# A change to a kernel

A Trainium2 kernel in raw Bass. Each change is traced through the code before it is run; then its result is given, and at the end why.

## The inputs

From the reference program:

~~~python
D_MODEL = 1024
BATCH = 1
SEQ = 256
DEPTH = 2
N_MIXERS = 2
N_A = (DEPTH + 1) // 2
N_B = DEPTH // 2
LRU_WIDTH = D_MODEL
N_LRU_BLOCKS = 4
LRU_BLOCK = LRU_WIDTH // N_LRU_BLOCKS
CONV_WIDTH = 4
LRU_C = 8.0
A_MIN = 0.9
A_MAX = 0.999
HEAD_DIM = 64
N_HEADS = D_MODEL // HEAD_DIM
Q_BLOCK = 128
D_FF = int(math.ceil(8 * D_MODEL / 3 / 256)) * 256
RMS_EPS = 1e-6
DEPTH_2 = 1
MOBA_HEADS = 8
MOBA_HEAD_DIM = 64
MOBA_BLOCK = 256
MOBA_TOPK = 3
MOBA_Q_CHUNK = 64
DIFF_HEADS = 4
DIFF_HEAD_DIM = 64
ATTN_Q_BLOCK = 128
ROPE_THETA = 10000.0
N_GROUPS = 4
EXPERTS_PER_GROUP = 8
N_EXPERTS = N_GROUPS * EXPERTS_PER_GROUP
EXPERT_TOPK = 2
D_EXPERT = 512
NORM_EPS = 1e-6
NEG_INF = -1e30
MOBA_WIDTH = MOBA_HEADS * MOBA_HEAD_DIM
DIFF_QK_WIDTH = DIFF_HEADS * 2 * DIFF_HEAD_DIM
DIFF_V_WIDTH = DIFF_HEADS * 2 * DIFF_HEAD_DIM
_SEGMENTS = (MOBA_WIDTH, MOBA_WIDTH, MOBA_WIDTH, DIFF_QK_WIDTH, DIFF_QK_WIDTH, DIFF_V_WIDTH, D_MODEL, D_MODEL)
IN_WIDTH = sum(_SEGMENTS)
def setup_inputs(seed=0):
    out = dict(first_inputs(seed))
    for name, value in second_inputs(seed + 1).items():
        if name != "x":
            out[name + "_2"] = value
    return out
def setup_inputs(seed=0):
    import zlib
    import numpy as np
    out = dict(_drawn_inputs(seed))
    spreads = {}
    factors = {'lru_gate_b': 8.0,
     'b_ada_2': 3.224,
     'norm1_g_2': 8.0,
     'lambda_q1_2': 8.0,
     'lambda_k1_2': 8.0,
     'lambda_k2_2': 8.0,
     'diff_subln_g_2': 8.0,
     'norm2_g_2': 5.242,
     'b_group_2': 7.684,
     'b_expert_2': 8.0,
     'final_g_2': 2.949}
    for name, (base, spread) in spreads.items():
        noise = np.random.default_rng([zlib.crc32(name.encode()), seed]).standard_normal(out[name].shape)
        drawn = base * np.exp(spread * noise) if base else spread * noise
        out[name] = jnp.asarray(drawn.astype(out[name].dtype))
    for name, factor in factors.items():
        out[name] = (out[name] * factor).astype(out[name].dtype)
    return out
~~~

## The kernel

This version passes the check below. Parts that the changes do not touch are left out, as marked.

~~~python
from contextlib import ExitStack
import numpy as np
import concourse.bass as bass
from concourse import mybir
F32 = mybir.dt.float32
F32R = mybir.dt.float32r
I32 = mybir.dt.int32
ALU = mybir.AluOpType
ACT = mybir.ActivationFunctionType
AX_X = mybir.AxisListType.X
P = 128
SEQ = 256
D = 1024
KC = D // P
TC = SEQ // P
# ... lines 16 to 22 left out
EC = D_EXP // P
SLOTS = 2 * SEQ
# ... lines 25 to 27 left out
EPS = 1e-6
# ... lines 29 to 32 left out
C_ID, C_AFTER, C_BEFORE, C_ONES, C_ROT, C_STICK, C_NEG = 0, 128, 256, 384, 512, 640, 1024
C_IOTA = 1408
N_CONST = C_IOTA + GRP
R_MIX, R_FFN, R_BIN, R_CW, R_CB, R_GB, R_LAM, R_BOUT, R_FIN1, N_ROWS_A = 0, 16, 32, 48, 80, 88, 104, 112, 120, 128
R_N1, R_N2, R_FIN, R_ADA, R_SUB, R_C, N_ROWS_B = 0, 8, 16, 24, 72, 73, 81
UNITS = ([f"rec{i}" for i in range(2)] + [f"gb{i}" for i in range(2)] + ["gates"] + [f"lo{i}" for i in range(2)]
         + [f"ffn0_{i}" for i in range(FFN_STEPS)]
         + ["q0", "q1", "k0", "k1", "v0", "v1", "wo0", "wo1"]
         + [f"ffn1_{i}" for i in range(FFN_STEPS)]
         + ["qm", "km", "vm", "qd", "kd", "vd", "gm0", "gm1", "gd0", "gd1", "pm", "pd", "out0", "out1"])
UNIT = 4096
FFN_UNIT = 6144
RING_A = 3 * UNIT
MATRIX = 4096
PART_PAIRS = ((0, 0), (1, 0), (0, 1))
UNIT_NO = {n: i for i, n in enumerate(UNITS)}
TILES = ([f"rec{i}" for i in range(4)] + [f"gb{i}" for i in range(4)] + [f"gate{n}_{g}" for n in range(4) for g in range(2)]
         + [f"q{i}" for i in range(4)] + [f"k{i}" for i in range(4)] + [f"v{i}" for i in range(4)]
         + ["qm0", "qm1", "km0", "km1", "vm0", "vm1", "qd0", "qd1", "kd0", "kd1", "vd0", "vd1"]
         + [f"rot{i}" for i in range(8)]
# ... lines 53 to 56 left out
LAST_TILE = {"rec0": "rec1", "rec1": "rec3", "gb0": "gb1", "gb1": "gb3", "gates": "gate3_1", "q0": "q1", "q1": "q3", "k0": "k1",
             "k1": "k3", "v0": "v1", "v1": "v3", "qm": "qm1", "km": "km1", "vm": "vm1", "qd": "qd1", "kd": "kd1", "vd": "vd1",
# ... lines 59 to 69 left out
    before = []
# ... lines 71 to 74 left out
def program(nc, a, ys, out):
    places, unit_before = ring_places()
    with ExitStack() as ctx:
# ... lines 78 to 84 left out
        xT = sb("xT", [P, KC, SEQ])
# ... lines 86 to 90 left out
        rstd = sb("rstd", [P, SEQ])
        ada = sb("ada", [P, 48])
# ... lines 93 to 96 left out
        ps = ctx.enter_context(nc.psum_tensor("ps", [P, 8, 512], F32))
        ident = cst[:, C_ID:C_ID + P]
        after = cst[:, C_AFTER:C_AFTER + P]
        before = cst[:, C_BEFORE:C_BEFORE + P]
        ones = cst[:, C_ONES:C_ONES + P]
# ... lines 102 to 109 left out
        hT = fm(0)
        WORK = 2048
        rec = flat(WORK, KC * (SEQ + 3)).rearrange("p (k t) -> p k t", k=KC)
# ... lines 113 to 126 left out
        qm, km = fm(WORK, 4), fm(WORK + 1024, 4)
# ... lines 128 to 154 left out
        def col(row, table=0):
            i = row + (N_ROWS_A if table else 0)
            return cols[:, i:i + 1]
# ... lines 158 to 171 left out
        x_ready = sem("x_ready")
        sq_done, sum_done, ms_done, root_done = (sem(n) for n in ("sq_done", "sum_done", "ms_done", "root_done"))
        h_part, h_ready = sem("h_part"), sem("h_ready")
# ... lines 175 to 200 left out
        u_hi, u_lo, d_hi, d_lo = ([sem(f"{n}{h}") for h in range(2)] for n in ("u_hi", "u_lo", "d_hi", "d_lo"))
# ... lines 202 to 210 left out
        def unit_view(name):
            at, _ = places[UNIT_NO[name]]
            v = ring_a[:, at:at + UNIT]
            if name == "gates":
                return v.rearrange("p (g n c d) -> p g n c d", g=2, n=4, c=2)
            if name[:2] in ("lo", "wo", "pm", "pd") or name[:3] == "out":
                return v.rearrange("p (k f) -> p k f", k=4)
            return v.rearrange("p (k f) -> p k f", k=KC)
# ... lines 219 to 275 left out
        u_place, d_place = kf(ring_a[:, 0:MATRIX], KC), kf(ring_a[:, MATRIX:2 * MATRIX], EC)
        u_part = [kf(parts[:, i * MATRIX:(i + 1) * MATRIX], KC) for i in range(2)]
        d_part = [kf(parts[:, (2 + i) * MATRIX:(3 + i) * MATRIX], EC) for i in range(2)]
# ... lines 279 to 286 left out
        def load_matrix(eng, dst, w, e, done):
            eng.dma_start(dst, a[w][0, bass.ds(e, 1)].rearrange("e (k p) f -> p (e k) f", p=P)).then_inc(done, 16)
        block = ctx.enter_context(nc.Block())
        @block.sync
        def _(sp):
            sp.dma_start(xtok, a["x"][0].rearrange("(c p) f -> p c f", p=P)).then_inc(xtok_in, 16)
            def load_unit(name):
                n = UNIT_NO[name]
                if unit_before[n]:
                    wait_used(sp, unit_before[n])
                s, _ = load_count[name]
                dst = unit_view(name)
# ... lines 299 to 304 left out
                sp.dma_start(dst, unit_source(name)).then_inc(a_loaded[s], 16)
            def load_ffn(layer, i, slot, free=None):
                g, u, dn = ffn_views(slot)
                if free is not None:
                    sp.wait_ge(fu_lo, free)
                w_in, w_out = a["ffn_w_in"][layer], a["ffn_w_out"][layer]
                sp.dma_start(g, w_in[:, bass.ds(i * FFN_COLS, FFN_COLS)].rearrange("(k p) n -> p k n", p=P)).then_inc(fi_loaded[slot], 16)
                sp.dma_start(u, w_in[:, bass.ds(i * FFN_COLS + D_FF, FFN_COLS)].rearrange("(k p) n -> p k n", p=P)).then_inc(fi_loaded[slot], 16)
                if free is not None:
                    sp.wait_ge(fd_lo, free)
                sp.dma_start(dn, w_out[bass.ds(i * FFN_COLS, FFN_COLS), :].rearrange("(k p) n -> p k n", p=P)).then_inc(fo_loaded[slot], 16)
            def load_ffn_layer(layer):
                for i in range(2):
                    wait_used(sp, unit_before[UNIT_NO[f"ffn{layer}_{i}"]])
                    load_ffn(layer, i, i)
                gu = layer * FFN_STEPS + 1
                with sp.Fori(0, (FFN_STEPS - 3) // 2) as j:
# ... lines 322 to 324 left out
            for name in UNITS:
# ... lines 326 to 329 left out
                load_unit(name)
                if name in ("wo1", "qm"):
# ... lines 332 to 338 stand in the diff
            load_matrix(sp, d_place, "w_down_2", 0, d_loaded)
            def store_window(q, count, slots):
                for h in range(2):
                    sp.wait_ge(y_ev[q][h], count + 2 - q)
                sp.dma_start(ys[slots, :], yE).then_inc(y_stored[q], 16)
            def store_expert(e):
                start = start_of(sp, e)
                n_more, before_more = more_windows(sp, e)
                store_window(0, e, window(start, 0))
                with sp.If(n_more > 0), sp.Fori(0, n_more) as w:
                    store_window(1, before_more + w, window(start, w + 1))
# ... lines 350 to 355 stand in the diff
            with sp.Fori(0, N_EXP // 2 - 1) as j:
                for s in range(2):
# ... lines 358 to 360 left out
                    sp.wait_ge(g_used, e + 1)
                    load_matrix(sp, g_place[s], "w_gate_2", e + 2, g_loaded[s])
# ... lines 363 to 365 left out
            sp.wait_ge(y_stored[0], 16 * N_EXP + 16)
            sp.wait_ge(g_used, N_EXP)
            sp.dma_start(ystok, ys[0:SLOTS, :].rearrange("(s p) f -> p s f", p=P)).then_inc(ystok_in, 16)
            sp.wait_ge(fin_ev, 4)
            sp.dma_start(out[0].rearrange("(c p) f -> p c f", p=P), otok).then_inc(stored, 16)
            sp.wait_ge(stored, 16)
        @block.gpsimd
        def _(pool):
            rows = [
# ... lines 375 to 382 left out
                (rows_a, R_FIN1, a["final_norm"].rearrange("(k p) -> k p", p=P)),
# ... lines 384 to 391 left out
            for dst, r, src in rows:
                pool.dma_start(dst[r:r + src.shape[0], :], src).then_inc(rows_in, 16)
# ... lines 394 to 397 left out
            for u in range(12):
                if u >= 2:
                    pool.wait_ge(ada_used, u - 1)
                dst = ring_b[:, (u % 2) * UNIT:(u % 2 + 1) * UNIT].rearrange("p (k f) -> p k f", k=KC)
                pool.dma_start(dst, a["w_ada_2"][0][:, u * 512:(u + 1) * 512].rearrange("(k p) n -> p k n", p=P)).then_inc(ada_loaded[u % 2], 16)
# ... lines 403 to 409 stand in the diff
            pool.wait_ge(gather_ev, KC + 1)
            pool.wait_ge(combT_ev, 2)
            pool.wait_ge(info_ready, 1)
            def rows_of(q, slots):
# ... lines 414 to 416 left out
                nc.gpsimd.tensor_tensor(xp[1], xw, xp[0].bitcast(F32), ALU.subtract).then_inc(xp_ready[q], 1)
            with pool.Fori(0, N_EXP) as e:
                start = start_of(pool, e)
# ... lines 420 to 425 stand in the diff
                    pool.wait_ge(y_stored[1], 16 * (before_more + w) + 16)
        @block.scalar
        def _(act):
            n_chain = [0]
            def link(ins):
                n_chain[0] += 1
# ... lines 432 to 447 stand in the diff
            lam = cols[:, R_LAM:R_LAM + 8]
            act.wait_ge(setup_ev, 2)
# ... lines 450 to 452 left out
            nc.scalar.activation(small[:, 272:280], small[:, 272:280], ACT.Ln, bias=1.0).then_inc(sp8_ready, 1)
# ... lines 454 to 456 left out
            for i in range(4):
                wait_tile(act, f"rec{i}")
                for d in range(2):
                    m = 2 * i + d
                    ins = nc.scalar.activation(rec[:, m, 3:], bank(f"rec{i}")[:, d * 256:(d + 1) * 256], ACT.Identity, bias=col(R_BIN + 8 + m))
                ins.then_inc(evac_sem(f"rec{i}"), 1)
            for i in range(4):
                wait_tile(act, f"gb{i}")
                for d in range(2):
                    m = 2 * i + d
                    ins = nc.scalar.activation(gl[:, m], bank(f"gb{i}")[:, d * 256:(d + 1) * 256], ACT.Gelu_apprx_tanh, bias=col(R_BIN + m))
                ins.then_inc(evac_sem(f"gb{i}"), 1)
            for n in range(4):
                for g in range(2):
                    name = f"gate{n}_{g}"
                    wait_tile(act, name)
                    for d in range(2):
                        m = 2 * n + d
                        dst = (hT, ib)[g][:, m]
# ... lines 476 to 494 left out
            def ffn_norm(n, layer):
# ... lines 496 to 498 left out
                for k in range(KC):
                    act.wait_ge(h_part, KC * layer + k + 1)
                    nc.scalar.activation(h_part_of[0][:, k], hT[:, k], ACT.Copy).then_inc(fh_hi, 1)
# ... lines 502 to 532 left out
            def soft(h):
# ... lines 534 to 539 left out
                nc.scalar.activation(sk_e[b], sk_e[b], ACT.Ln, bias=1.0).then_inc(soft_done, 1)
# ... lines 541 to 543 left out
            def o_copy(c):
                act.wait_ge(o_done, 2 * c + 2)
                nc.scalar.activation(hT[:, c], ps[:, 4 + c % 2, 0:256], ACT.Copy).then_inc(o_evac, 1)
# ... lines 547 to 586 left out
            def av_copy(u):
                act.wait_ge(av_done, u + 1)
                dst = qm[:, u // 2] if u < 8 else qd[:, u - 8]
                nc.scalar.activation(dst, ps[:, 7, 0:256], ACT.Copy).then_inc(av_evac, 1)
            def gate(name, dst):
                wait_tile(act, name)
                nc.scalar.activation(dst, bank(name), ACT.Sigmoid).then_inc(evac_sem(name), 1)
# ... lines 594 to 608 left out
            nc.scalar.activation(fm(0, 4), qd, ACT.Square).then_inc(osq_done, 1)
# ... lines 610 to 614 left out
            for c in range(TC):
                act.wait_ge(gmax_done, 1)
                ins = nc.scalar.activation(small[:, 100 + 4 * c:104 + 4 * c], small[:, 36 * c:36 * c + 4], ACT.Exp,
                                           bias=small[:, 96 + c:97 + c], accum_out=small[:, 110 + c:111 + c])
# ... lines 619 to 637 left out
            def expert(e):
                nc.scalar.activation(small[:, 264:265], small[:, 256:257], ACT.Silu)
                act.wait_ge(u_loaded, 16 * e + 16)
                for h in range(2):
                    cols_h = slice(h * 256, (h + 1) * 256)
                    nc.scalar.activation(u_part[0][:, :, cols_h], u_place[:, :, cols_h], ACT.Copy).then_inc(u_hi[h], 1)
                act.wait_ge(d_loaded, 16 * e + 16)
                for h in range(2):
                    nc.scalar.activation(d_part[0][:, 2 * h:2 * h + 2], d_place[:, 2 * h:2 * h + 2], ACT.Copy).then_inc(d_hi[h], 1)
# ... lines 647 to 654 left out
            nc.scalar.nop().then_inc(y_ev[0][0], 1)
            nc.scalar.nop().then_inc(y_stored[0], 16)
# ... lines 657 to 664 left out
        def _(dve):
            n_chain = [0]
            def link(ins):
# ... lines 668 to 688 stand in the diff
            nc.vector.tensor_copy(cols[:, N_ROWS_A:], ps[:, 5, 0:N_ROWS_B]).then_inc(setup_ev, 1)
            dve.wait_ge(setup_ev, 2)
            nc.vector.memset(rec[:, :, 0:3], 0.0).then_inc(pad_zero, 1)
            norm_scale(0, lambda k: col(R_MIX + k), h_ready)
            dve.wait_ge(sp8_ready, 1)
            link(nc.vector.tensor_scalar(small[:, 280:288], cols[:, R_LAM:R_LAM + 8], -1.0, 0.0, ALU.mult, ALU.max))
            link(nc.vector.tensor_tensor(small[:, 280:288], small[:, 280:288], small[:, 272:280], ALU.add))
            link(nc.vector.tensor_scalar(small[:, 280:288], small[:, 280:288], 8.0, None, ALU.mult))
            nc.vector.tensor_scalar(small[:, 288:296], small[:, 280:288], -1.0, None, ALU.mult).then_inc(sp8_ready, 1)
            for hf in range(2):
                ms = range(HALF * hf, HALF * hf + HALF)
                wait_evac(dve, f"rec{2 * hf}")
                wait_evac(dve, f"rec{2 * hf + 1}")
                for m in ms:
                    ins = nc.vector.tensor_scalar(cv[:, m], rec[:, m, 3:3 + SEQ], col(R_CW + 24 + m), col(R_CB + m), ALU.mult, ALU.add)
                link(ins)
                for j in range(3):
                    for m in ms:
                        ins = nc.vector.scalar_tensor_tensor(out=cv[:, m], in0=rec[:, m, j:j + SEQ], scalar=col(R_CW + 8 * j + m),
                                                             in1=cv[:, m], op0=ALU.mult, op1=ALU.add)
# ... lines 709 to 711 left out
            for hf in range(2):
                hs = slice(HALF * hf, HALF * hf + HALF)
# ... lines 714 to 719 left out
                link(nc.vector.tensor_scalar(cv[:, hs], tb[:, hs], 1.0, None, ALU.add))
# ... lines 721 to 723 left out
            for hf in range(2):
                hs = slice(HALF * hf, HALF * hf + HALF)
                dve.wait_ge(mult_done, hf + 1)
                link(nc.vector.tensor_tensor(ib[:, hs], ib[:, hs], tb[:, hs], ALU.mult))
                for m in range(HALF * hf, HALF * hf + HALF):
                    ins = nc.vector.tensor_tensor_scan(cv[:, m], hT[:, m], ib[:, m], 0.0, ALU.mult, ALU.add)
                link(ins)
                for m in range(HALF * hf, HALF * hf + HALF):
                    nc.vector.tensor_tensor(gl[:, m], gl[:, m], cv[:, m], ALU.mult).then_inc(y_done, 1)
            wait_used(dve, "lo1")
# ... lines 734 to 745 stand in the diff
            def split_g(slot, n):
                subtract(fg_part[1], ffn_views(slot)[0], fg_part[0], fg_hi, n + 1, fg_lo)
            def split_u(slot, n):
                subtract(fu_part[1], ffn_views(slot)[1], fu_part[0], fu_hi, n + 1, fu_lo)
            def ffn_norm(n, layer, gains):
                split_g(0, layer * FFN_STEPS)
# ... lines 752 to 758 stand in the diff
                def step(s, n, following=True):
                    if following:
# ... lines 761 to 765 left out
                    subtract(hid_part[s][1], hid[:, s], hid_part[s][0], ffn_hid_hi, n + 1, ffn_hid_lo)
                    if following:
                        split_u(1 - s, n + 1)
                    subtract(fd_part[1], ffn_views(s)[2], fd_part[0], fd_hi, n + 1, fd_lo)
# ... lines 770 to 775 left out
            ffn_norm(1, 0, lambda k: col(R_FFN + k))
            ffn(0)
            add_residual(f"ffn0_{FFN_STEPS - 1}")
            norm_scale(2, lambda k: col(R_MIX + KC + k), h_ready)
# ... lines 780 to 793 left out
            link(nc.vector.tensor_tensor(ada[:], ps[:, 6, 0:48], cols[:, N_ROWS_A + R_ADA:N_ROWS_A + R_ADA + 48], ALU.add))
            link(nc.vector.scalar_tensor_tensor(out=gain[:, 0], in0=ada[:, 8:16], scalar=1.0, in1=cols[:, N_ROWS_A + R_N1:N_ROWS_A + R_N1 + 8],
                                                op0=ALU.add, op1=ALU.mult))
            nc.vector.scalar_tensor_tensor(out=gain[:, 1], in0=ada[:, 32:40], scalar=1.0, in1=cols[:, N_ROWS_A + R_N2:N_ROWS_A + R_N2 + 8],
                                           op0=ALU.add, op1=ALU.mult).then_inc(mod_ready, 1)
            def soft_mask(h):
# ... lines 800 to 805 left out
                link(nc.vector.tensor_tensor(sk_p[b], sk_p[b], sk_e[b], ALU.add))
                link(nc.vector.scalar_tensor_tensor(out=sk_t[b], in0=ps[:, b, 0:384], scalar=SCALE, in1=sk_p[b], op0=ALU.mult, op1=ALU.subtract))
                nc.vector.tensor_tensor(sk_p[b], sk_p[b], stick, ALU.mult).then_inc(spm_done, 1)
            def argument(h):
                b = h % 2
                dve.wait_ge(suf_done, h + 1)
                nc.vector.tensor_tensor(sk_t[b], sk_t[b], ps[:, 2 + b, 0:384], ALU.subtract).then_inc(arg_done, 1)
# ... lines 813 to 816 left out
                argument(h)
            add_residual("wo1")
# ... lines 819 to 825 stand in the diff
                link(nc.vector.tensor_tensor(small[:, 2 * i * HD:(2 * i + 1) * HD], small[:, 2 * i * HD:(2 * i + 1) * HD],
                                             small[:, (2 * i + 1) * HD:(2 * i + 2) * HD], ALU.mult))
                ins = nc.vector.reduce_sum(small[:, 298 + i:299 + i], small[:, 2 * i * HD:(2 * i + 1) * HD], AX_X)
                ins.then_inc(mod_ready, 1)
            norm_scale(5, lambda k: gain[:, 0, k:k + 1])
            dve.wait_ge(rope_in, 16)
            for i, (nm, x) in enumerate((("qm", qm), ("km", km), ("qd", qd), ("kd", kd))):
                for d in range(2):
# ... lines 834 to 843 left out
                    ins = nc.vector.tensor_tensor(xx, t3, u3, ALU.add)
# ... lines 845 to 847 left out
            link(nc.vector.tensor_tensor(small[:, 302:303], small[:, 300:301], small[:, 301:302], ALU.subtract))
            link(nc.vector.tensor_scalar(small[:, 302:303], small[:, 302:303], LAM_INIT, None, ALU.add))
# ... lines 850 to 891 left out
            link(nc.vector.tensor_scalar(flat(0, 1024), ps[:, 4:6, :].rearrange("p b n -> p (b n)"), 1.0 / P, EPS, ALU.mult, ALU.add))
            nc.vector.nop().then_inc(oms_done, 1)
            dve.wait_ge(oroot_done, 1)
            link(nc.vector.reciprocal(flat(0, 1024), flat(0, 1024)))
            link(nc.vector.tensor_scalar(small[:, 303:304], col(R_SUB, 1), 1.0 - LAM_INIT, None, ALU.mult))
# ... lines 897 to 903 left out
            for i in range(4):
# ... lines 905 to 910 left out
                nc.vector.tensor_tensor(gm[:, 2 * i:2 * i + 2], gm[:, 2 * i:2 * i + 2], g2, ALU.add).then_inc(merged_ready, 1)
            def gated_residual(at, bank0):
# ... lines 913 to 919 stand in the diff
            dve.wait_ge(logit_done, 1)
            def sm(lo, n=1):
# ... lines 922 to 928 left out
            both(lambda c: V.tensor_tensor(sm(LG + 36 * c, 36), ps[:, 4, 36 * c:36 * c + 36], bias36[:], ALU.add))
# ... lines 930 to 933 left out
            def first_max(src, n, top, dst, tmp):
                both(lambda c: V.tensor_scalar(sm(dst(c), n), sm(src(c), n), sm(top(c)), -64.0, ALU.is_equal, ALU.mult))
                both(lambda c: V.tensor_tensor(sm(dst(c), n), sm(dst(c), n), iota8[:, 0:n], ALU.add))
                both(lambda c: V.tensor_reduce(sm(tmp + c), sm(dst(c), n), AX_X, ALU.min))
                both(lambda c: V.tensor_scalar(sm(dst(c), n), sm(dst(c), n), sm(tmp + c), None, ALU.is_equal))
            first_max(lambda c: LG + 36 * c, 4, lambda c: 94 + c, lambda c: OHG + 4 * c, 116)
            both(lambda c: V.tensor_scalar(sm(EM + 8 * c, 8), sm(LG + 36 * c + 4, 8), sm(OHG + 4 * c), None, ALU.mult))
            for g in range(1, N_GRP):
                both(lambda c: V.scalar_tensor_tensor(out=sm(EM + 8 * c, 8), in0=sm(LG + 36 * c + 4 + 8 * g, 8), scalar=sm(OHG + 4 * c + g),
                                                      in1=sm(EM + 8 * c, 8), op0=ALU.mult, op1=ALU.add))
            both(lambda c: V.reduce_max(sm(118 + c), sm(EM + 8 * c, 8), AX_X))
            first_max(lambda c: EM + 8 * c, 8, lambda c: 118 + c, lambda c: 136 + 8 * c, 116)
            both(lambda c: V.scalar_tensor_tensor(out=sm(EM + 8 * c, 8), in0=sm(136 + 8 * c, 8), scalar=-3e38, in1=sm(EM + 8 * c, 8),
                                                  op0=ALU.mult, op1=ALU.add))
# ... lines 948 to 963 left out
            V.tensor_tensor(sm(320, 64), sm(O1, 64), sm(O2, 64), ALU.add).then_inc(mask_ready, 1)
# ... lines 965 to 978 left out
            V.nop().then_inc(pick_ready, 1)
# ... lines 980 to 983 left out
            V.nop().then_inc(comb_ready, 1)
            link(V.tensor_scalar(sm(96, 32), sm(32, 32), float(WIN), None, ALU.is_gt))
            for w in range(2, SEQ // WIN):
                link(V.scalar_tensor_tensor(out=sm(96, 32), in0=sm(32, 32), scalar=float(w * WIN), in1=sm(96, 32), op0=ALU.is_gt, op1=ALU.add))
            link(V.tensor_tensor_scan(sm(128, 32), cst[:, C_ONES:C_ONES + 32], sm(96, 32), 0.0, ALU.mult, ALU.add))
            link(V.tensor_tensor(sm(128, 32), sm(128, 32), sm(96, 32), ALU.subtract))
# ... lines 990 to 994 left out
            V.nop().then_inc(gather_ev, 1)
            dve.wait_ge(info_ready, 1)
            dve.wait_ge(combT_ev, 2)
            V.nop().then_inc(y_ev[0][1], 1)
            def dve_window(q, count, e):
                for h in range(2):
# ... lines 1001 to 1008 left out
                    V.tensor_tensor(hidT[1][:, 2 * h:2 * h + 2], turned, hidT[0][:, 2 * h:2 * h + 2].bitcast(F32), ALU.subtract).then_inc(hidT_lo[q][h], 1)
# ... lines 1010 to 1012 left out
            with dve.Fori(0, N_EXP) as e:
                for h in range(2):
# ... lines 1015 to 1024 stand in the diff
                    dve_window(1, before_more + w, e)
                    dve.wait_ge(y_stored[1], 16 * (before_more + w) + 16)
            dve.wait_ge(y2_done, 1)
            gated_residual(40, 0)
            norm_scale(7, lambda k: col(R_FIN + k, 1), h_ready)
        @block.tensor
# ... lines 1031 to 1038 stand in the diff
                t = TILE_NO[name]
# ... lines 1040 to 1049 stand in the diff
                b = start_tile(name)
                for k in range(KC):
                    ins = mm(b, x[:, k, c * P:(c + 1) * P], w[:, k], start=(k == 0), stop=(k == KC - 1))
                ins.then_inc(tile_done, 1)
            def accumulate(w, kn, k_first, rhs, first, last):
                for k in range(kn):
                    r = rhs(k_first + k)
                    for f in range(KC):
                        ins = mm(ps[:, 4 + f // 2, (f % 2) * 256:(f % 2 + 1) * 256], w[:, k, f * P:(f + 1) * P], r,
                                 start=(first and k == 0 and f % 2 == 0), stop=(last and k == kn - 1), skip_group_check=True)
# ... lines 1060 to 1065 left out
                        ins = nc.tensor.transpose(ps[:, q, d * 256 + c * P:d * 256 + (c + 1) * P], xtok[:, c, (2 * q + d) * P:(2 * q + d + 1) * P], ident)
                ins.then_inc(setup_pe, 1)
            pe.wait_ge(rows_in, 16 * 15)
# ... lines 1069 to 1081 stand in the diff
                if n % 2 == 0:
                    pe.wait_ge(conv_done, n // 2 + 1)
                for g in range(2):
                    b = start_tile(f"gate{n}_{g}")
                    for d in range(2):
                        for c in range(2):
                            ins = mm(b[:, d * 256:(d + 1) * 256], w[:, g, n, c, d * P:(d + 1) * P], cv[:, 2 * n + c], start=(c == 0), stop=(c == 1))
                    ins.then_inc(tile_done, 1)
            for u in range(2):
                wait_unit(pe, f"lo{u}")
                for k in range(4):
                    pe.wait_ge(y_done, 4 * u + k + 1)
                    ins = accumulate(unit_view(f"lo{u}")[:, k:k + 1], 1, 4 * u + k, lambda k: gl[:, k], u == 0 and k == 0, u == 1 and k == 3)
                ins.then_inc(unit_summed, 1)
            def ffn(layer):
                base = layer * FFN_STEPS
                def half(w, b, wait_rows):
                    for d in range(2):
                        for k in range(KC):
                            if wait_rows and d == 0:
                                pe.wait_ge(fh_lo, KC * layer + k + 1)
                            for i, (px, pw) in enumerate(PART_PAIRS):
                                ins = mm(ps[:, b, d * 256:(d + 1) * 256], w[pw][:, k, d * P:(d + 1) * P], h_part_of[px][:, k],
# ... lines 1105 to 1111 left out
                def down(slot, step, first=False, last=False):
                    pe.wait_ge(fd_lo, step + 1)
                    pe.wait_ge(ffn_hid_lo, step + 1)
                    for i, (px, pw) in enumerate(PART_PAIRS):
                        ins = accumulate(fd_part[pw], 2, 0, lambda k: hid_part[slot][px][:, k * 256:(k + 1) * 256], first and i == 0, last and i == 2)
# ... lines 1117 to 1125 left out
                gate_up(0, base + FFN_STEPS - 1)
                down(1, base + FFN_STEPS - 2)
                down(0, base + FFN_STEPS - 1, last=True)
# ... lines 1129 to 1135 stand in the diff
                    ins = mm(ps[:, 6, 4 * u + j:4 * u + j + 1], ada_acc[:, u % 2, j * P:(j + 1) * P], ones[:, 0:1], start=True, stop=True)
                ins.then_inc(ada_psum, 1)
            n_ada = 0
            for nm in ("q", "k"):
# ... lines 1140 to 1146 stand in the diff
                wait_unit(pe, f"v{u}")
                for c in range(TC):
                    token_major(f"v{2 * u + c}", unit_view(f"v{u}"), hT, c)
# ... lines 1150 to 1153 left out
            def scores(h):
# ... lines 1155 to 1158 left out
                mm(b[:, 0:256], k[:, 0:P], q, start=True, stop=True)
                mm(b[:, 256:384], k[:, P:], q[:, P:], start=True, stop=True).then_inc(z_done, 1)
            def suffix(h):
# ... lines 1162 to 1165 left out
                mm(b[:, 0:384], after, sk_p[h % 2], start=True, stop=False, skip_group_check=True)
                mm(b[:, 128:256], ones, sk_p[h % 2][:, 256:384], start=False, stop=True, skip_group_check=True).then_inc(suf_done, 1)
            def values(h):
# ... lines 1169 to 1173 left out
                mm(b[:, 0:256], vtok[:, 0, h * HD:(h + 1) * HD], sk_e[h % 2][:, 0:256], start=True, stop=False, skip_group_check=True)
                mm(b[:, 128:256], vtok[:, 1, h * HD:(h + 1) * HD], sk_e[h % 2][:, 256:384], start=False, stop=True, skip_group_check=True).then_inc(o_done, 1)
# ... lines 1176 to 1185 left out
            for u in range(2):
                wait_unit(pe, f"wo{u}")
                ins = accumulate(unit_view(f"wo{u}"), 4, 4 * u, lambda k: hT[:, k], u == 0, u == 1)
                ins.then_inc(unit_summed, 1)
            norm_sums(3)
# ... lines 1191 to 1204 stand in the diff
                    b = start_tile(f"rot{2 * i + d}")
                    for kk in range(2):
                        ins = mm(b[:, kk * 256:(kk + 1) * 256], rot, x[:, 2 * d + kk], start=True, stop=True)
                    ins.then_inc(tile_done, 1)
            def softmax_scores(s):
                q, k = (qm, km) if s < 8 else (qd, kd)
# ... lines 1211 to 1214 left out
                mm(b[:, 0:128], q[lo:lo + HD, c, 0:P], k[lo:lo + HD, c, 0:P], start=True, stop=True)
                mm(b[:, 128:384], q[lo:lo + HD, c, P:], k[lo:lo + HD, c, :], start=True, stop=True).then_inc(s_done, 1)
# ... lines 1217 to 1222 left out
            def gate_tile(nm, i):
                if i % 2 == 0:
                    wait_unit(pe, f"{nm}{i // 2}")
                product_pair(f"{nm}{i}", unit_view(f"{nm}{i // 2}"), 2 * (i % 2), KC, hT)
# ... lines 1227 to 1229 left out
            for u in range(12):
# ... lines 1231 to 1253 left out
                mm(b[:, 0:256], v0, pt[:, 0:256], start=True, stop=False, skip_group_check=True)
                mm(b[:, 128:256], v1, pt[:, 256:384], start=False, stop=True, skip_group_check=True).then_inc(av_done, 1)
            pe.wait_ge(osq_done, 1)
            for i in range(4):
                ins = mm(ps[:, 4 + i // 2, (i % 2) * 256:(i % 2 + 1) * 256], ones, fm(0, 4)[:, i], start=True, stop=True)
            ins.then_inc(osum_done, 1)
            wait_unit(pe, "pm")
            for i in range(4):
                product_pair(f"ym{i}", unit_view("pm"), 2 * i, 4, qm)
            pe.wait_ge(on_ready, 1)
            wait_unit(pe, "pd")
            for i in range(4):
                product_pair(f"yd{i}", unit_view("pd"), 2 * i, 4, qd)
            for u in range(2):
                wait_unit(pe, f"out{u}")
                pe.wait_ge(merged_ready, 2 * u + 2)
# ... lines 1270 to 1279 stand in the diff
                for j in range(4):
                    ins = nc.tensor.transpose(ps[:, q, j * P:(j + 1) * P], hT[:, 4 * (q % 2) + j, (q // 2) * P:(q // 2 + 1) * P], ident)
# ... lines 1282 to 1284 left out
            mm(ps[:, 5, 0:32], before, m0, start=True, stop=True)
            mm(ps[:, 5, 32:64], ones, m0, start=True, stop=False)
            mm(ps[:, 5, 32:64], before, m1, start=False, stop=True)
            mm(ps[:, 5, 64:96], ones, m0, start=True, stop=False)
            mm(ps[:, 5, 64:96], ones, m1, start=False, stop=True).then_inc(pos_done, 1)
# ... lines 1290 to 1292 left out
            for k in range(KC):
                if k >= 4:
                    pe.wait_ge(gather_ev, k - 3)
                for c in range(TC):
                    ins = mm(ps[:, k % 4, :], h2tok[:, c, k * P:(k + 1) * P], pick[:, c], start=(c == 0), stop=(c == TC - 1))
# ... lines 1298 to 1307 left out
            def pe_window(q, count, e, wg, load):
# ... lines 1309 to 1334 left out
                pe.wait_ge(d_lo[0], e + 1)
# ... lines 1336 to 1343 left out
                pe.wait_ge(d_lo[1], e + 1)
# ... lines 1345 to 1355 left out
            nc.tensor.nop().then_inc(up_done[0][1], 1)
# ... lines 1357 to 1360 left out
            for f in range(KC):
                for s in range(SC):
# ... lines 1363 to 1371 stand in the diff
    i = np.arange(P)
    table = np.zeros((P, N_CONST), np.float32)
# ... lines 1374 to 1384 left out
    table[:, C_STICK:C_STICK + 384] = np.concatenate([strict, np.ones((P, P)), strict], axis=1)
# ... lines 1386 to 1389 left out
    ang = (inv[:, None] * np.arange(SEQ, dtype=np.float32)[None, :]).astype(np.float32)
# ... lines 1391 to 1413 left out
~~~

## The check

Each version is built for the chip and then run in the instruction-level simulator with its race detector on. The run must end, and the outputs must be finite and agree with the reference within bounds. A version can fail by a data race, a semaphore race, a deadlock, NaN or inf, wrong values, a read of memory that it has not written, or a refusal by the build. The simulator fills memory that was never written with NaN and refuses most reads of bytes that still belong to an earlier tile.

## Change 1, to the kernel above

~~~diff
--- before.py
+++ after.py
@@ -332,7 +332,7 @@
                     sp.wait_ge(ada_used, 12)
                     load_matrix(sp, g_place[name == "qm"], "w_gate_2", int(name == "qm"), g_loaded[name == "qm"])
                 if name == "kd":
-                    sp.wait_ge(h_ready, 4)
+                    sp.wait_ge(h_ready, 4 * KC)
                     sp.dma_start(rope, a["rope"]).then_inc(rope_in, 16)
             wait_used(sp, "out1")
             load_matrix(sp, u_place, "w_up_2", 0, u_loaded)
@@ -350,6 +350,7 @@
             def load_after(e):
                 sp.wait_ge(u_lo[1], e + 1)
                 load_matrix(sp, u_place, "w_up_2", e + 1, u_loaded)
+                sp.wait_ge(d_lo[0], e + 1)
                 sp.wait_ge(d_lo[1], e + 1)
                 load_matrix(sp, d_place, "w_down_2", e + 1, d_loaded)
             sp.wait_ge(info_ready, 1)
@@ -403,7 +404,7 @@
             for h in range(HEADS):
                 pool.wait_ge(w_exp, h + 1)
                 nc.gpsimd.tensor_tensor(sk_e[h % 2], sk_e[h % 2], stick, ALU.mult).then_inc(w_done, 1)
-            pool.wait_ge(x_ready, 7)
+            pool.wait_ge(x_ready, 4 * 7)
             pool.dma_start(w_route[:, :, 0:N_GRP], a["w_group_2"][0].rearrange("(k p) n -> p k n", p=P)).then_inc(route_in, 16)
             pool.dma_start(w_route[:, :, N_GRP:], a["w_expert_2"][0].rearrange("(k p) n -> p k n", p=P)).then_inc(route_in, 16)
             pool.dma_start(slot_no, a["slot_numbers"]).then_inc(slotno_in, 16)
@@ -420,6 +421,8 @@
                 n_more, before_more = more_windows(pool, e)
                 pool.wait_ge(up_done[0][1], e + 1)
                 rows_of(0, window(start, 0))
+                pool.wait_ge(d_hi[1], e + 1)
+                nc.gpsimd.tensor_tensor(d_part[1][:, 2:4], d_place[:, 2:4], d_part[0][:, 2:4].bitcast(F32), ALU.subtract).then_inc(d_lo[1], 1)
                 with pool.If(n_more > 0), pool.Fori(0, n_more) as w:
                     pool.wait_ge(up_done[0][1], e + 2)
                     rows_of(1, window(start, w + 1))
@@ -432,16 +435,16 @@
                 ins.then_inc(act_ch, 1)
                 act.wait_ge(act_ch, n_chain[0])
             def norm_square(n):
-                act.wait_ge(x_ready, n + 1)
-                nc.scalar.activation(hT, xT[:], ACT.Square).then_inc(sq_done, 1)
+                for b in range(4):
+                    act.wait_ge(x_ready, 4 * n + b + 1)
+                    nc.scalar.activation(hT[:, 2 * b:2 * b + 2], xT[:, 2 * b:2 * b + 2], ACT.Square).then_inc(sq_done, 1)
             def norm_root(n):
                 act.wait_ge(ms_done, n + 1)
                 nc.scalar.activation(rstd[:], rstd[:], ACT.Sqrt).then_inc(root_done, 1)
             def norm_shift(n, shift):
                 for k in range(KC):
                     act.wait_ge(h_part, KC * (n - 3) + k + 1)
-                    ins = nc.scalar.activation(hT[:, k], hT[:, k], ACT.Identity, bias=ada[:, shift + k:shift + k + 1])
-                ins.then_inc(h_ready, 1)
+                    nc.scalar.activation(hT[:, k], hT[:, k], ACT.Identity, bias=ada[:, shift + k:shift + k + 1]).then_inc(h_ready, 1)
             def copy_pair(name, dst, func=ACT.Copy):
                 wait_tile(act, name)
                 nc.scalar.activation(dst, bank(name), func).then_inc(evac_sem(name), 1)
@@ -668,21 +671,20 @@
                 n_chain[0] += 1
                 ins.then_inc(dve_ch, 1)
                 dve.wait_ge(dve_ch, n_chain[0])
-            def norm_scale(n, gains, last=None, dst=hT):
+            def norm_scale(n, gains, done=h_part):
+                dst = xT if done is x_ready else hT
                 dve.wait_ge(sum_done, n + 1)
                 nc.vector.tensor_scalar(rstd[:], ps[:, 7, 0:SEQ], 1.0 / D, EPS, ALU.mult, ALU.add).then_inc(ms_done, 1)
                 dve.wait_ge(root_done, n + 1)
                 link(nc.vector.reciprocal(rstd[:], rstd[:]))
                 for k in range(KC):
                     ins = nc.vector.scalar_tensor_tensor(out=dst[:, k], in0=xT[:, k], scalar=gains(k), in1=rstd[:], op0=ALU.mult, op1=ALU.mult)
-                    if last is None:
-                        ins.then_inc(h_part, 1)
-                if last is not None:
-                    ins.then_inc(last, 1)
+                    if done is not x_ready or k % 2 == 1:
+                        ins.then_inc(done, 1)
             for q in range(4):
                 dve.wait_ge(setup_pe, q + 1)
                 ins = nc.vector.tensor_copy(xT[:, 2 * q:2 * q + 2], ps[:, q, :].rearrange("p (k t) -> p k t", k=2))
-            ins.then_inc(x_ready, 1)
+                ins.then_inc(x_ready, 1)
             dve.wait_ge(setup_pe, 5)
             nc.vector.tensor_copy(cols[:, 0:N_ROWS_A], ps[:, 4, 0:N_ROWS_A]).then_inc(setup_ev, 1)
             dve.wait_ge(setup_pe, 6)
@@ -734,12 +736,13 @@
             for k in range(KC):
                 ins = nc.vector.scalar_tensor_tensor(out=xT[:, k], in0=ps[:, 4 + k // 2, (k % 2) * 256:(k % 2 + 1) * 256], scalar=col(R_BOUT + k),
                                                      in1=xT[:, k], op0=ALU.add, op1=ALU.add)
-            ins.then_inc(x_ready, 1)
+                if k % 2 == 1:
+                    ins.then_inc(x_ready, 1)
             def add_residual(last):
                 wait_used(dve, last)
                 for b in range(4):
                     ins = nc.vector.tensor_tensor(xT[:, 2 * b:2 * b + 2], ps[:, 4 + b, :].rearrange("p (k t) -> p k t", k=2), xT[:, 2 * b:2 * b + 2], ALU.add)
-                ins.then_inc(x_ready, 1)
+                    ins.then_inc(x_ready, 1)
             def subtract(lo, whole, hi, hi_sem, count, done):
                 dve.wait_ge(hi_sem, count)
                 nc.vector.tensor_tensor(lo, whole, hi.bitcast(F32), ALU.subtract).then_inc(done, 1)
@@ -752,7 +755,7 @@
                 norm_scale(n, gains)
                 for k in range(KC):
                     subtract(h_part_of[1][:, k], hT[:, k], h_part_of[0][:, k], fh_hi, KC * layer + k + 1, fh_lo)
-                nc.vector.nop().then_inc(h_ready, 1)
+                nc.vector.nop().then_inc(h_ready, KC)
                 split_u(0, layer * FFN_STEPS)
             def ffn(layer):
                 base = layer * FFN_STEPS
@@ -819,7 +822,7 @@
             ffn_norm(3, 1, lambda k: col(R_FFN + KC + k))
             ffn(1)
             add_residual(f"ffn1_{FFN_STEPS - 1}")
-            norm_scale(4, lambda k: col(R_FIN1 + k), x_ready, xT)
+            norm_scale(4, lambda k: col(R_FIN1 + k), x_ready)
             dve.wait_ge(mod_ready, 2)
             dve.wait_ge(lam_in, 16 * 6)
             for i in range(2):
@@ -913,7 +916,8 @@
                 for k in range(KC):
                     ins = nc.vector.scalar_tensor_tensor(out=xT[:, k], in0=ps[:, bank0 + k // 2, (k % 2) * 256:(k % 2 + 1) * 256],
                                                          scalar=ada[:, at + k:at + k + 1], in1=xT[:, k], op0=ALU.mult, op1=ALU.add)
-                ins.then_inc(x_ready, 1)
+                    if k % 2 == 1:
+                        ins.then_inc(x_ready, 1)
             wait_used(dve, "out1")
             gated_residual(16, 4)
             norm_scale(6, lambda k: gain[:, 1, k:k + 1])
@@ -1015,10 +1019,8 @@
                     cols_h = slice(h * 256, (h + 1) * 256)
                     dve.wait_ge(u_hi[h], e + 1)
                     V.tensor_tensor(u_part[1][:, :, cols_h], u_place[:, :, cols_h], u_part[0][:, :, cols_h].bitcast(F32), ALU.subtract).then_inc(u_lo[h], 1)
-                for h in range(2):
-                    k2 = slice(2 * h, 2 * h + 2)
-                    dve.wait_ge(d_hi[h], e + 1)
-                    V.tensor_tensor(d_part[1][:, k2], d_place[:, k2], d_part[0][:, k2].bitcast(F32), ALU.subtract).then_inc(d_lo[h], 1)
+                dve.wait_ge(d_hi[0], e + 1)
+                V.tensor_tensor(d_part[1][:, 0:2], d_place[:, 0:2], d_part[0][:, 0:2].bitcast(F32), ALU.subtract).then_inc(d_lo[0], 1)
                 n_more, before_more = more_windows(dve, e)
                 dve_window(0, e, e)
                 with dve.If(n_more > 0), dve.Fori(0, n_more) as w:
@@ -1031,8 +1033,9 @@
         def _(pe):
             mm = nc.tensor.matmul
             def norm_sums(n):
-                pe.wait_ge(sq_done, n + 1)
                 for k in range(KC):
+                    if k % 2 == 0:
+                        pe.wait_ge(sq_done, 4 * n + k // 2 + 1)
                     ins = mm(ps[:, 7, 0:SEQ], ones, hT[:, k], start=(k == 0), stop=(k == KC - 1))
                 ins.then_inc(sum_done, 1)
             def start_tile(name):
@@ -1040,10 +1043,14 @@
                 if t >= 4:
                     pe.wait_ge(evac[t % 4], t // 4)
                 return bank(name)
-            def product_pair(name, w, m, kn, rhs):
+            def wait_rows(i, k):
+                pe.wait_ge(h_ready, KC * i + k + 1)
+            def product_pair(name, w, m, kn, rhs, norm=None):
                 b = start_tile(name)
                 for d in range(2):
                     for k in range(kn):
+                        if norm is not None and d == 0:
+                            wait_rows(norm, k)
                         ins = mm(b[:, d * 256:(d + 1) * 256], w[:, k, (m + d) * P:(m + d + 1) * P], rhs[:, k], start=(k == 0), stop=(k == kn - 1))
                 ins.then_inc(tile_done, 1)
             def token_major(name, w, x, c):
@@ -1069,13 +1076,12 @@
             nc.tensor.transpose(ps[:, 4, 0:N_ROWS_A], rows_a[0:N_ROWS_A, :], ident[0:N_ROWS_A, 0:N_ROWS_A]).then_inc(setup_pe, 1)
             nc.tensor.transpose(ps[:, 5, 0:N_ROWS_B], rows_b[0:N_ROWS_B, :], ident[0:N_ROWS_B, 0:N_ROWS_B]).then_inc(setup_pe, 1)
             norm_sums(0)
-            pe.wait_ge(h_ready, 1)
             for nm in ("rec", "gb"):
                 for u in range(2):
                     wait_unit(pe, f"{nm}{u}")
                     w = unit_view(f"{nm}{u}")
                     for h in range(2):
-                        product_pair(f"{nm}{2 * u + h}", w, 2 * h, KC, hT)
+                        product_pair(f"{nm}{2 * u + h}", w, 2 * h, KC, hT, 0 if (nm, u, h) == ("rec", 0, 0) else None)
             pe.wait_ge(gates_in, 16 * 8)
             w = unit_view("gates")
             for n in range(4):
@@ -1129,7 +1135,6 @@
             norm_sums(1)
             ffn(0)
             norm_sums(2)
-            pe.wait_ge(h_ready, 3)
             def ada_sum(u):
                 pe.wait_ge(ada_used, u + 1)
                 for j in range(4):
@@ -1140,7 +1145,7 @@
                 for u in range(2):
                     wait_unit(pe, f"{nm}{u}")
                     for h in range(2):
-                        product_pair(f"{nm}{2 * u + h}", unit_view(f"{nm}{u}"), 2 * h, KC, hT)
+                        product_pair(f"{nm}{2 * u + h}", unit_view(f"{nm}{u}"), 2 * h, KC, hT, 2 if (nm, u, h) == ("q", 0, 0) else None)
                         ada_sum(n_ada)
                         n_ada += 1
             for u in range(2):
@@ -1191,14 +1196,13 @@
             ffn(1)
             norm_sums(4)
             norm_sums(5)
-            pe.wait_ge(h_ready, 5)
             for nm in ("qm", "km", "vm", "qd", "kd", "vd"):
                 wait_unit(pe, nm)
                 for h in range(2):
                     if nm[0] == "v":
                         token_major(f"{nm}{h}", unit_view(nm), hT, h)
                     else:
-                        product_pair(f"{nm}{h}", unit_view(nm), 2 * h, KC, hT)
+                        product_pair(f"{nm}{h}", unit_view(nm), 2 * h, KC, hT, 4 if (nm, h) == ("qm", 0) else None)
             for i, (nm, x) in enumerate((("qm", qm), ("km", km), ("qd", qd), ("kd", kd))):
                 for d in range(2):
                     wait_evac(pe, f"{nm}{d}")
@@ -1270,10 +1274,10 @@
                 ins = accumulate(unit_view(f"out{u}"), 4, 4 * u, lambda k: gm[:, k], u == 0, u == 1)
                 ins.then_inc(unit_summed, 1)
             norm_sums(6)
-            pe.wait_ge(h_ready, 6)
             pe.wait_ge(route_in, 32)
             for c in range(TC):
                 for k in range(KC):
+                    wait_rows(5, k)
                     ins = mm(ps[:, 4, 36 * c:36 * c + 36], hT[:, k, c * P:(c + 1) * P], w_route[:, k], start=(k == 0), stop=(k == KC - 1))
             ins.then_inc(logit_done, 1)
             for q in range(4):
@@ -1363,9 +1367,9 @@
                     ins = mm(ps[:, f // 2, (f % 2) * 256:(f % 2 + 1) * 256], ystok[:, s, f * P:(f + 1) * P], combT[:, s], start=(s == 0), stop=(s == SC - 1))
             ins.then_inc(y2_done, 1)
             norm_sums(7)
-            pe.wait_ge(h_ready, 7)
             for q in range(4):
                 for j in range(4):
+                    wait_rows(6, 4 * (q % 2) + j)
                     ins = nc.tensor.transpose(ps[:, q, j * P:(j + 1) * P], hT[:, 4 * (q % 2) + j, (q // 2) * P:(q // 2 + 1) * P], ident)
                 ins.then_inc(fin_pe, 1)
 def constant_arrays():
~~~

### Trace

1. Diff, in order.
 - SP: the `rope` load waits `h_ready` 32 instead of 4. `load_after` adds a wait on `d_lo[0]`.
 - Pool: the route load waits `x_ready` 28. The expert loop gains a wait on `d_hi[1]` and a subtract into `d_part[1][:, 2:4]` that raises `d_lo[1]`.
 - ACT: `norm_square` becomes four pieces over `xT`/`hT`, with four `x_ready` waits and four `sq_done` increments. `norm_shift` raises `h_ready` per chunk.
 - DVE: `norm_scale` takes `done`. The setup copies, the LRU residual, `add_residual` and `gated_residual` raise `x_ready` four times each. The `ffn_norm` nop adds KC. The call for norm 4 drops `xT`. The second half of the `d_part` subtract leaves DVE.
 - PE: `norm_sums` waits `sq_done` per pair of chunks, on PSUM bank 7. `wait_rows` on `h_ready` goes into `product_pair`, the route product and the last transposes, and four whole-vector `h_ready` waits plus the final one go.

2. Do the `x_ready` counts agree? Setup gives 4, the LRU residual 8, ffn0 12, wo1 16, ffn1 20, `norm_scale(4, ..., x_ready)` at k=1,3,5,7 gives 24, `gated_residual(16, 4)` 28, `gated_residual(40, 0)` 32. `norm_square(n)` waits 4n+1 to 4n+4, so n=0 takes 1..4, n=5 takes 21..24 and n=7 takes 29..32. Pool's 28 is the end of n=6, as its old 7 was. The counts are consistent.

3. Do the `h_ready` counts agree? Norm 0 gives 8, the norm 1 nop 16, norm 2 24, the norm 3 nop 32, `norm_shift` for 5 gives 40 and for 6 gives 48, norm 7 gives 56. `wait_rows(0)` needs 1..8, index 2 needs 17..24, index 4 needs 33..40, index 5 needs 41..48, index 6 needs 49..56. SP's 32 is the norm 3 nop. A nop adding more than 1 already stands in the kernel: `nc.scalar.nop().then_inc(y_stored[0], 16)`. `h_part` is raised by norms 1, 3, 5, 6; `norm_shift(5)` waits 17..24 and `norm_shift(6)` 25..32. All are met.

4. Does `norm_scale` keep its destinations? `dst = xT if done is x_ready else hT` yields `xT` only for norm 4. The call `norm_scale(0, ..., h_ready)` passes its third argument into `done`, which keeps `hT`. Closed.

5. Setup, n=0: ACT writes `hT[:, 0:2]` behind `setup_ev` 2 and `x_ready` 1, and PE transposes `xtok` into banks 0..3. Whether `xtok` shares bytes with `hT` is decided in lines left out, so nothing is claimed. The DVE copies read banks 0..3, while `norm_sums(0)` writes bank 7. PE is in order and its setup transposes precede that. No PSUM overlap here.

6. n=1 is where the LRU residual is read out. `accumulate` writes `ps[:, 4 + f // 2, ...]`, banks 4, 5, 6, 7. DVE passes `wait_used(dve, "lo1")` and then runs k=0..7 reading `ps[:, 4 + k // 2, (k % 2) * 256:...]`:
 - k=0,1 read bank 4, then `x_ready` = 5;
 - k=2,3 read bank 5, then 6;
 - k=4,5 read bank 6, then 7;
 - k=6,7 read bank 7, then 8.

 ACT passes `x_ready` 4·1+0+1 = 5, squares `xT[:, 0:2]` and raises `sq_done` to 5. PE, with its `lo1` matmuls issued, runs `norm_sums(1)`: at k=0 it waits `sq_done` 4·1+0+1 = 5 and then issues `mm(ps[:, 7, 0:SEQ], ones, hT[:, k], start=(k == 0), ...)`.

 Question: what orders this write of bank 7, columns 0..255, after DVE's k=6 read of bank 7, columns 0..255? The chain behind `sq_done` 5 reaches back only to DVE's k=1 instruction. The old code waited `sq_done` 2, which came from one Square after one `x_ready` raised by k=7, so it covered the bank 7 reads. PE has no other wait there: the diff context shows `norm_sums(1)` directly before `ffn(0)`, and the printed body of `norm_sums` holds only the new wait. The `start=True` matmul overwrites the very partial sum that DVE has still to add to `xT[:, 6]`. Nothing closes this.

7. Is it reached on every run? The write and the read are unordered by any semaphore whatever the timing. If the matmul lands first, chunk 6 of the residual takes a sum of squares. If they coincide, the Trainium skill's PSUM page says that TensorE writing a bank and quadrant while VectorE reads it raises a collision, disjoint columns included; so k=7's read of columns 256..511 is exposed as well.

8. The same shape repeats. `add_residual` reads `ps[:, 4 + b]`, with b=3 being bank 7, and raises `x_ready` after b=0; `norm_sums(2)`, `(3)` and `(4)` then write bank 7. `gated_residual(16, 4)` reads bank 7 at k=6,7 before norm 6. Two cases escape. Norm 5 follows `norm_scale(4)`, whose only PSUM read is finished before `root_done`. Norm 7 follows `gated_residual(40, 0)`, which reads banks 0..3.

9. WAR on `hT` under the early squares: each residual sits behind `wait_used` or `y2_done`, so the PE readers of the old `hT` are finished at the first `x_ready`. For norm 5, DVE waited on `sum_done` for norm 4 before scaling, which covers the PE reads of the old squares. Closed.

10. Per-chunk product waits: at d=0 each k waits for its own row, and d=1 reuses rows already waited for. The final transposes q=0 and q=1 wait rows 0..7, and banks 0..3 were consumed by `gated_residual(40, 0)` before `norm_scale(7)` began. The route product writes bank 4 after chunk 0 of norm 6 has been scaled, so DVE's reads there, which come before `norm_scale(6)`, are over.

11. Pool's subtract has SBUF operands `d_place` and `d_part` and the same form as the printed `xp` subtract. It waits `d_hi[1]` e+1, and SP waits `d_lo[0]` and `d_lo[1]` before overwriting `d_place`. PE waits both `d_lo[0]` and `d_lo[1]`. ACT raises `d_hi[1]` from its copy of `d_place` after `d_loaded`, without waiting for the same expert's Pool subtract, so the printed lines show no cycle. The release of the old `d_part` is in left-out ACT lines.

12. Forecast: the counts hold together, and the fault met first is the unordered pair on PSUM bank 7 at norm 1: PE's `norm_sums(1)` start matmul against DVE's residual reads for k=6,7. It needs no particular schedule for a race detector to see it, and it precedes any comparison of outputs. Wrong values would be the consequence, ranked behind it.

Verdict before the run: it fails with a data race (chance of passing: 3 in 100).

### Result

The version failed with a data race.

~~~text
PsumBankConflict: PSUM bank conflict (core 0): PE WRITE(ps) and the earlier DVE READ(ps) both use PSUM bank 7, partitions 0-31, and nothing orders them: the earlier instruction is DVE instruction #88 and engine PE is only synchronized with DVE instructions through #83.
Prior Instruction I-1741 : DVE TensorScalarPtr out=[dt.float32@xT_set+1536:[[2048, 128], [1, 256]]] in=[dt.float32@ps_set+3584:[[4096, 128], [1, 256]], dt.float32@cols_set+118:[[209, 128], [1, 1]], dt.float32@xT_set+1536:[[2048, 128], [1, 256]]] op0=AluOpType.add reverse0=False op1=AluOpType.add reverse1=False apply_transpose=False is_tensor_scalar_addr=False is_scalar_tensor_tensor=True is_tensor_tensor_scan=False negate_second_output=False 
Current Instruction I-3369 :  PE Matmult wait:S[sq_done]>=5 out=[dt.float32@ps_set+3584:[[4096, 128], [1, 256]]] in=[dt.float32@big_set:[[11776, 128], [1, 256]], dt.float32@cst_set+384:[[1416, 128], [1, 128]]] start_tensor_calc=True stop_tensor_calc=False tile_size=(128, 128) tile_position=(0, 0) 
~~~

## Trying a fix

Step 6 found this fault: sq_done 5 is the PE wait printed at I-3369, the norm_sums(1) start matmul, and DVE #88 (I-1741, xT offset 1536) is the k=6 residual read of bank 7. The chain reaches only #83. Step 8 lists the repeats.

~~~diff
--- before.py
+++ after.py
@@ -1034,4 +1034,5 @@
             mm = nc.tensor.matmul
             def norm_sums(n):
+                pe.wait_ge(x_ready, 4 * n + 4)
                 for k in range(KC):
                     if k % 2 == 0:
~~~

At norm 1 the wait is for x_ready 8, raised by DVE's k=7 read, so both bank 7 reads precede the start matmul; norms 2, 3, 4 and 6 get the same order. The four squares stay split. No cycle arises: DVE raises 4n+4 before it waits for sum_done n+1, and norm 5's 24 needs only norm 4's sums. A fault in left-out lines, such as the release of d_part or a reuse of hT, could still surface. Chance of passing: 82 in 100.

The patched version passed the check.

The run confirms that ordering PE's start matmul behind the DVE reads of bank 7 ends the conflict; the patched version was not run on a chip. It cures norms 1, 2, 3, 4 and 6 but gives up the overlap of their sum matmuls with the residual; the split squares stay. At norms 0, 5 and 7 the wait adds more order than needed. The residuals before norms 1, 2, 3, 4 and 6 read banks 4 to 7, and the one before norm 7 reads banks 0 to 3.

## Why change 1 failed

Accesses of two engines to one PSUM bank in the same quadrant must be ordered by a semaphore. The check enforces this, and the Trainium skill's PSUM page asks for it. Before the change the single `x_ready` increment came from the residual's last instruction, so the one Square, and PE behind it, came after all its reads.

A chip could compute wrong values. Depending on timing, the matmul overwrites a sum still to be added, or collides with the read. How often this happens was not measured.

The trace in hindsight. Step 6 decided it, and it holds, as does step 8's list of the repeats. Recounted, `x_ready` ends at 32 and `h_ready` at 56, and the norms exposed in bank 7 are 1, 2, 3, 4 and 6.

The patched version orders those repeats too, with the same wait in `norm_sums`; no run tested them alone. Step 5 (`xtok` against `hT`) and step 11 (release of the old `d_part`) rested on left-out lines. The pass leaves no fault there that the check sees.

To carry over. When one whole-vector semaphore is split into per-chunk increments, list everything the last increment used to cover. Here that included the producer's later reads of the PSUM bank that the early consumer's matmul writes.
